# A change to a kernel

A Trainium2 kernel in raw Bass. Each change is traced through the code before it is run; then its result is given, and at the end why.

## The inputs

From the reference program:

~~~python
D_MODEL = 1024
BATCH = 1
SEQ = 256
DEPTH = 1
D_MIX = D_MODEL
D_CONV = D_MIX // 2
CONV_GROUPS = 8
D_GLA = D_MIX - D_CONV
GLA_HEADS = 4
HEAD_V = D_GLA // GLA_HEADS
HEAD_K = HEAD_V // 2
D_GLA_K = GLA_HEADS * HEAD_K
GATE_RANK = 16
GATE_NORMALIZER = 16.0
CHUNK = 64
D_FF = 2816
CONV_WIDTH = 3
EPS = 1e-6
SPLIT_SIZES = (D_CONV, D_CONV, D_CONV,
               D_GLA_K, D_GLA_K, D_GLA, D_GLA,
               GATE_RANK, GATE_RANK)
D_IN = sum(SPLIT_SIZES)
QBLK = 128
P_DIM = 256
MLA_HEADS = 8
Q_LORA = 256
KV_LORA = 128
NOPE_D = 64
ROPE_D = 32
V_D = 64
ROPE_THETA = 10000.0
ML_HEADS = 4
ML_HD = 128
ML_W = ML_HEADS * ML_HD
CONV_K = 4
MIX_W = MLA_HEADS * V_D + ML_W
IN_W = Q_LORA + KV_LORA + ROPE_D + ML_W + ML_W + ML_HEADS + ML_HEADS
N_GROUPS = 4
EXPERTS_PER_GROUP = 8
N_EXPERTS = N_GROUPS * EXPERTS_PER_GROUP
TOP_K = 2
D_EXPERT = 256
MOE_BLK = 128
_drawn_inputs = setup_inputs
def setup_inputs(seed=0):
    out = dict(first_inputs(seed))
    for name, value in second_inputs(seed + 1).items():
        if name != "x":
            out[name + "_2"] = value
    return out
def setup_inputs(seed=0):
    import zlib
    import numpy as np
    out = dict(_drawn_inputs(seed))
    spreads = {}
    factors = {'gate_bias_fwd': 2.871,
     'gate_bias_bwd': 2.804,
     'q_norm_g_2': 8.0,
     'kv_norm_g_2': 7.984,
     'conv_b_2': 3.882,
     'b_igate_2': 64.0,
     'mh_norm_g_2': 13.791,
     'ml_skip_2': 24.863,
     'b_router_group_2': 64.0,
     'b_router_expert_2': 42.057,
     'norm_ple_g_2': 64.0,
     'norm_ffn_g_2': 6.189}
    for name, (base, spread) in spreads.items():
        noise = np.random.default_rng([zlib.crc32(name.encode()), seed]).standard_normal(out[name].shape)
        drawn = base * np.exp(spread * noise) if base else spread * noise
        out[name] = jnp.asarray(drawn.astype(out[name].dtype))
    for name, factor in factors.items():
        out[name] = (out[name] * factor).astype(out[name].dtype)
    return out
~~~

## The kernel

This version passes the check below. Parts that the changes do not touch are left out, as marked.

~~~python
from contextlib import ExitStack
import numpy as np
import concourse.bass as bass
from concourse import mybir
F32 = mybir.dt.float32
F32R = mybir.dt.float32r
BF16 = mybir.dt.bfloat16
I32 = mybir.dt.int32
ALU = mybir.AluOpType
ACT = mybir.ActivationFunctionType
AX = mybir.AxisListType.X
P = 128
SEQ = 256
TB = SEQ // P
D = 1024
KD = D // P
EPS = 1e-6
# ... lines 18 to 23 left out
NT = D_FF // P
NPAIR = NT // 2
# ... lines 26 to 35 left out
COLS = 4
CAP = P // COLS
# ... lines 38 to 42 left out
UNIT = 4096
# ... lines 44 to 47 left out
ROWS = (("norm_mix_pre", 8), ("norm_ffn_pre", 8), ("conv_a", 12), ("gate_bias_fwd", 2), ("gate_bias_bwd", 2),
        ("gla_head_norm", 1), ("norm_mix_g_2", 8), ("q_norm_g_2", 2), ("kv_norm_g_2", 1), ("conv_w_2", 16),
        ("conv_b_2", 4), ("mh_norm_g_2", 4), ("ml_skip_2", 4), ("norm_ffn_g_2", 8), ("norm_ple_g_2", 8))
def build(nc, a, out):
    with ExitStack() as ctx:
        sems = {}
        STEPS = {
            "pe_mix1": (("lr_done", 1), ("q_done", 1), ("pre_done", 2), ("k_done", 1), ("v_done", 2), ("gc_done", 2),
                        ("scores_done", 4), ("kot_done", 2), ("gv_done", 2), ("kv_done", 3), ("gb_done", 2),
                        ("o_done", 2), ("go_done", 2), ("onT_done", 2)),
            "pe_mix2": (("icol_done", 1), ("c_done", 2), ("if_done", 1), ("kr_done", 1), ("xm_done", 2), ("cT_done", 2),
                        ("z2_done", 2), ("qa_done", 4), ("ka_done", 4), ("v2_done", 2), ("gT_done", 1), ("negM_done", 2),
                        ("mq_done", 2), ("mk_done", 2), ("mv_done", 2)),
            "pe_route": (("hmT_done", 2), ("y2_done", 2), ("logits_done", 1), ("pT_done", 1), ("rank_done", 1)),
            "act_mix1": (("lr_ready", 1), ("q_ready", 1), ("ln_ready", 1), ("k_ready", 1), ("v_ready", 2),
                         ("exp_ready", 4), ("gc_ready", 2), ("kot_ready", 2), ("gb_ready", 2),
                         ("osq_ready", 1), ("ostd_ready", 1), ("sgo_ready", 2)),
            "act_mix2": (("cstd_ready", 1), ("gln_ready", 1), ("cs_ready", 2), ("xm_ready", 2), ("sz_ready", 2),
# ... lines 66 to 83 left out
        def sig(name):
            name = shared[name][0] if name in shared else name
            if name not in sems:
                sems[name] = ctx.enter_context(nc.semaphore(name))
            return sems[name]
        def sb(name, shape, dt=F32):
            return ctx.enter_context(nc.sbuf_tensor(name, shape, dt))
        ps = ctx.enter_context(nc.psum_tensor("ps", [P, 8, 512], F32))
        x_tok = sb("x_tok", [P, TB, D])
        hh_at = -(-nc.sbuf_base // 32) * 32
        hh = sb("hh", [P, 2 * TB * D])
        hn = hh[:, 0:TB * D].rearrange("p (b d) -> p b d", b=TB)
        hT = hh[:, TB * D:2 * TB * D].rearrange("p (k t) -> p k t", k=KD)
        W_at = -(-nc.sbuf_base // 32) * 32
        W = sb("W", [P, SLOTS * UNIT])
        junk_at = -(-nc.sbuf_base // 32) * 32
        junk = sb("junk", [P, D])
        gbc = sb("gbc", [P, D])
        ident = sb("ident", [P, P])
        ones = sb("ones", [P, P])
        zb = sb("zb", [P, 512], BF16)
        mask2 = sb("mask2", [P, 2, P])
        epsc = sb("epsc", [P, 1])
        prow = sb("prow", [P, P])
        par = sb("par", [P, P])
        stat = sb("stat", [P, 64])
        small = sb("small", [P, 48])
        cw = sb("cw", [P, 132])[:]
# ... lines 112 to 130 left out
        def v3(t, a_):
            return t.rearrange("p (a b) -> p a b", a=a_)
# ... lines 133 to 176 left out
        invrow = take(32)
        wif = v3(take(64), KD)
        cwp = [take(12) for _ in range(2)]
# ... lines 180 to 188 left out
        frow3 = hn[0:44, 0, 0:3 * P].rearrange("r (t c) -> r t c", t=3)
# ... lines 190 to 192 left out
        uact = [v3(take(512), 2) for _ in range(2)]
        gact = [v3(take(512), 2) for _ in range(2)]
        cgt = [v3(take(512), 2) for _ in range(2)]
        cvt = [v3(take(512), 2) for _ in range(2)]
        KEEP = off[0]
        assert (arena_at // 4 + KEEP) % 8 == 0
        w_up_hl = [v4(t, 4, KD) for t in split_pair("w_up", arena_at, KEEP, 4096)]
# ... lines 200 to 205 stand in the diff
        sinT = take(256)
        region = take(1536)
        krw = v3(region[:, 0:256], KD)
        uqw = region[:, 256:768].rearrange("p (k h c) -> p k h c", k=2, h=A_HEADS)
# ... lines 210 to 285 left out
        def par_c(name, i, n=1):
            c = col[name] + i
            return par[:, c:c + n]
# ... lines 289 to 317 left out
        U = [W[:, s * UNIT:(s + 1) * UNIT].rearrange("p (k g n) -> p k g n", k=KD, g=2) for s in (2, 3)]
        DN = [W[:, 4 * UNIT + s * 2048:4 * UNIT + (s + 1) * 2048].rearrange("p (i n) -> p i n", i=2) for s in (0, 1)]
        KV_AT = (((5, 0), (1, 0), (5, 256)), ((0, 0), (6, 0), (0, 256)))
# ... lines 321 to 483 left out
        def _(act):
            def link(ins, count=[0]):
                count[0] += 1
                ins.then_inc(sig("act_chain"), 1)
                act.wait_ge(sig("act_chain"), count[0])
            act.dma_start(prow[0:NROW, :], a["rows"]).then_inc(sig("rows_landed"), 16)
            act.dma_start(frow3, a["conv_ffn"][0].rearrange("t (r c) -> r t c", c=P)).then_inc(sig("frow_landed"), 16)
            def norm(r, halves=range(TB)):
                for b in halves:
                    if r == 0:
                        act.wait_ge(sig("x_landed"), 32)
                    else:
                        act.wait_ge(sig("x_ready"), 2 * (r - 1) + b + 1)
                    link(act.activation(junk[:], x_tok[:, b, :], ACT.Square, scale=D ** -0.5,
                                        accum_out=stat[:, 4 * r + b:4 * r + b + 1]))
                    if r == 0 and b == 0:
# ... lines 500 to 513 stand in the diff
            for j in range(4):
                b, h = divmod(j, 2)
                act.wait_ge(sig("hT_ready"), j + 1)
                o = (slice(None), slice(4 * h, 4 * h + 4), slice(b * P, b * P + P))
                act.copy(h1[0][o], hT[o]).then_inc(sig("h1_high"), 1)
            def round_panel(n, chunks=range(4)):
# ... lines 520 to 522 left out
                for c in chunks:
                    act.copy(piece(panel_hl(n)[0], n, c), piece(panel(n), n, c)).then_inc(sig("dense_high"), 1)
            round_panel(0)
            act.wait_ge(sig("lr_done"), at("lr_done", 1))
            act.copy(lr[0:48], ps[0:48, 2, 0:SEQ]).then_inc(sig("lr_ready"), 1)
            round_panel(1)
            act.wait_ge(sig("q_done"), at("q_done", 1))
            act.mul(qT, ps[:, 3, :], 0.125).then_inc(sig("q_ready"), 1)
# ... lines 531 to 533 left out
            act.activation(t1, t1, ACT.Ln, bias=1.0).then_inc(sig("ln_ready"), 1)
            act.wait_ge(sig("k_done"), at("k_done", 1))
            act.copy(kT, ps[:, 6, :]).then_inc(sig("k_ready"), 1)
            round_panel(2)
            for b in range(TB):
                act.wait_ge(sig("v_done"), at("v_done", b + 1))
                act.copy(v_tok[:, b, :], ps[:, (7, 2)[b], :]).then_inc(sig("v_ready"), 1)
            act.wait_ge(sig("cum_ready"), at("cum_ready", 1))
            act.activation(E1, cum, ACT.Exp, scale=1.0 / 16).then_inc(sig("exp_ready"), 1)
            act.activation(E2, cum, ACT.Exp, scale=-1.0 / 16).then_inc(sig("exp_ready"), 1)
            act.activation(dec, tot, ACT.Exp, scale=1.0 / 16).then_inc(sig("exp_ready"), 1)
            act.wait_ge(sig("rest_ready"), 1)
            act.activation(tmp, tmp, ACT.Exp, scale=1.0 / 16).then_inc(sig("exp_ready"), 1)
            round_panel(3)
            for h in range(2):
                act.wait_ge(sig("gc_done"), at("gc_done", h + 1))
                act.copy(gcT[:, 2 * h:2 * h + 2, :], ps[:, 3 + h, :]).then_inc(sig("gc_ready"), 1)
            round_panel(4)
            for b in range(TB):
                act.wait_ge(sig("kot_done"), at("kot_done", b + 1))
                act.copy(kot[:, b], ps[:, b, :]).then_inc(sig("kot_ready"), 1)
            round_panel(5)
            for h in range(2):
                act.wait_ge(sig("gb_done"), at("gb_done", h + 1))
                act.copy(gbT[:, 2 * h:2 * h + 2, :], ps[:, 2 + h, :]).then_inc(sig("gb_ready"), 1)
            round_panel(6, (0, 1))
            act.wait_ge(sig("o_done"), at("o_done", 2))
            act.activation(osq, ps[:, 6:8, :], ACT.Square).then_inc(sig("osq_ready"), 1)
            act.wait_ge(sig("ya_ready"), at("ya_ready", 1))
            act.copy(y1[0][:, 0:4, :], yT[:, 0:4, :]).then_inc(sig("y1_high"), 1)
            act.wait_ge(sig("oms_ready"), at("oms_ready", 1))
            act.activation(stat[:, 28:36], stat[:, 20:28], ACT.Sqrt, scale=1.0 / P, bias=epsc[:]).then_inc(sig("ostd_ready"), 1)
            round_panel(6, (2, 3))
# ... lines 567 to 572 stand in the diff
                act.wait_ge(sig("yb_ready"), at("yb_ready", b + 1))
# ... lines 574 to 594 stand in the diff
                act.wait_ge(sig("up_used"), p * 4 + 4)
                act.wait_ge(sig("cw_ready"), p + 1)
                if not (isinstance(p, int) and p == 0):
                    act.wait_ge(sig("uact_ready"), p)
# ... lines 599 to 605 stand in the diff
                    if not (isinstance(p, int) and p == 0):
                        act.wait_ge(sig("down_used"), p * 2 + i)
                    act.copy(w_dn_hl[0][:, i], DN[q][:, i]).then_inc(sig("down_high"), 1)
                act.wait_ge(sig("tap_done"), p * 8 + 9)
                act.activation(gact[q], cgt[q], ACT.Silu).then_inc(sig("gact_ready"), 1)
                act.wait_ge(sig("uact_ready"), p + 2)
                act.copy(uact_hl[0][:, q], uact[q]).then_inc(sig("uact_high"), 1)
            act.wait_ge(sig("x_ready"), 2)
            split_up(0, 0, 0)
            conv_mlp(0, 0, 0)
            with act.Fori(0, NPAIR // 2 - 1) as i:
# ... lines 617 to 625 stand in the diff
                    c = 48 + 2 * b + (o > 0)
                    link(act.activation(junk[:, 0:n], ps[:, 2 + b, o:o + n], ACT.Square, scale=float(n) ** -0.5,
                                        accum_out=stat[:, c:c + 1]))
            act.activation(stat[:, 48:52], stat[:, 48:52], ACT.Sqrt, bias=epsc[:]).then_inc(sig("cstd_ready"), 1)
            act.wait_ge(sig("gz_ready"), at("gz_ready", 2))
            link(act.activation(gat[0:4, 2, :], gat[0:4, 1, :], ACT.Abs))
            link(act.activation(gat[0:4, 2, :], gat[0:4, 2, :], ACT.Exp, scale=-1.0))
            act.activation(gat[0:4, 2, :], gat[0:4, 2, :], ACT.Ln, bias=1.0).then_inc(sig("gln_ready"), 1)
            act.wait_ge(sig("ang_ready"), 1)
            act.activation(cosT[64:96, :], cosT[64:96, :], ACT.Sin).then_inc(sig("cs_ready"), 1)
            act.activation(sinT[64:96, :], sinT[64:96, :], ACT.Sin, scale=sgn[64:96, :]).then_inc(sig("cs_ready"), 1)
            for h in range(2):
                act.wait_ge(sig("xm_done"), at("xm_done", h + 1))
                act.copy(xmT[:, 2 * h:2 * h + 2, 3:259], v3(ps[:, 6 + h, :], 2)).then_inc(sig("xm_ready"), 1)
            for h in range(2):
                act.wait_ge(sig("z2_done"), at("z2_done", h + 1))
                act.activation(szT[:, 2 * h:2 * h + 2, :], v3(ps[:, 2 + h, :], 2), ACT.Silu).then_inc(sig("sz_ready"), 1)
            for h in range(M_HEADS):
                act.wait_ge(sig("conv2_done"), at("conv2_done", h + 1))
                act.activation(xcT[:, h, :], xcT[:, h, :], ACT.Silu, bias=par_c("conv_b_2", h)).then_inc(sig("xc_ready"), 1)
            for hp in range(4):
                act.wait_ge(sig("qa_done"), at("qa_done", hp + 1))
                act.copy(qTa[0:64, 2 * hp:2 * hp + 2, :], v3(ps[0:64, 2 * (hp % 2), :], 2)).then_inc(sig("qn_ready"), 1)
            for hp in range(4):
                act.wait_ge(sig("ka_done"), at("ka_done", hp + 1))
                act.copy(kTa[0:64, 2 * hp:2 * hp + 2, :], v3(ps[0:64, 4 + hp, :], 2)).then_inc(sig("kn_ready"), 1)
            for b in range(TB):
                act.wait_ge(sig("v2_done"), at("v2_done", b + 1))
                act.copy(v2[:, b, :], ps[:, b, :]).then_inc(sig("v2_ready"), 1)
            act.wait_ge(sig("ucol_ready"), at("ucol_ready", 1))
            act.activation(ufl, ufl, ACT.Exp, scale=-1.0).then_inc(sig("floor_ready"), 1)
# ... lines 657 to 668 left out
            for i in range(2 * 4 + 2):
                if i < 8:
# ... lines 671 to 673 left out
                    for hh in range(2):
                        act.activation(sP[i % 2][:, hh, 0:nk], sP[i % 2][:, hh, 0:nk], ACT.Exp,
                                       bias=amx[i % 2][:, hh:hh + 1], accum_out=asum[i % 2][:, hh:hh + 1])\
# ... lines 677 to 719 left out
            for b in range(TB):
                act.wait_ge(sig("rple_ready"), b + 1)
                for half in range(2):
                    act.wait_ge(sig("pg_done"), 2 * b + half + 1)
                    act.activation(sgate[:, b, 512 * half:512 * half + 512], ps[:, 4 + 2 * b + half, :],
                                   ACT.Sigmoid, scale=stat[:, 18 + b:19 + b]).then_inc(sig("sgate_ready"), 1)
                act.activation(small[:, 42:43], epsc[:], ACT.Sqrt).then_inc(sig("table_ready"), 1)
                for half in range(2):
                    act.wait_ge(sig("xo_ready"), 2 * b + half + 1)
                    o = (slice(None), b, slice(512 * half, 512 * half + 512))
                    act.activation(junk[:, 512 * half:512 * half + 512], x_tok[o], ACT.Square, scale=D ** -0.5,
                                   accum_out=small[:, 34 + 2 * b + half:35 + 2 * b + half]).then_inc(sig("xsq_ready"), 1)
                act.wait_ge(sig("ms_ready"), b + 1)
                act.activation(stat[:, 22 + b:23 + b], small[:, 38 + b:39 + b], ACT.Sqrt,
                               bias=epsc[:]).then_inc(sig("fstd_ready"), 1)
        @block.vector
        def _(dve):
            def link(ins, count=[0]):
                count[0] += 1
                ins.then_inc(sig("dve_chain"), 1)
                dve.wait_ge(sig("dve_chain"), count[0])
            dve.wait_ge(sig("par_done"), 1)
            link(dve.tensor_copy(par[:, 0:NROW], ps[:, 7, 0:NROW]))
            for t in range(3):
                dve.tensor_copy(cw.rearrange("p (r g i t) -> p t g r i", g=2, i=2, t=3)[:, t],
                                ps[:, 7, 128 + 44 * t:172 + 44 * t].rearrange("p (g r i) -> p g r i", g=2, i=2)) \
                   .then_inc(sig("params_out"), 1)
            def norm(r, gain):
                for b in range(TB):
                    std = stat[:, 4 * r + 2 + b:4 * r + 3 + b]
                    dve.wait_ge(sig("std_ready"), 2 * r + b + 1)
                    link(dve.reciprocal(std, std))
                    dve.tensor_scalar(hn[:, b, :], x_tok[:, b, :], stat[:, 4 * r + 2 + b:4 * r + 3 + b], None,
                                      ALU.mult).then_inc(sig("hn_ready"), 1)
                for j in range(4):
                    b, h = divmod(j, 2)
                    dve.wait_ge(sig("hT_done"), 4 * r + j + 1)
                    dve.tensor_tensor(hT[:, 4 * h:4 * h + 4, b * P:(b + 1) * P],
# ... lines 758 to 772 stand in the diff
                o = (slice(None), slice(4 * h, 4 * h + 4), slice(b * P, b * P + P))
                dve.wait_ge(sig("h1_high"), j + 1)
                dve.tensor_tensor(h1[1][o], hT[o], h1[0][o].bitcast(F32), ALU.subtract).then_inc(sig("h1_low"), 1)
            def remainder(n, chunks=range(4)):
                for c in chunks:
                    dve.wait_ge(sig("dense_high"), 4 * n + c + 1)
                    dve.tensor_tensor(piece(panel_hl(n)[1], n, c), piece(panel(n), n, c),
                                      piece(panel_hl(n)[0], n, c).bitcast(F32), ALU.subtract).then_inc(sig("dense_low"), 1)
            remainder(0)
            remainder(1)
            for d, name in enumerate(("gate_bias_fwd", "gate_bias_bwd")):
                dve.wait_ge(sig("pre_done"), at("pre_done", d + 1))
                dve.tensor_tensor(v3(zz[:, d, :], 2), v3(ps[:, 4 + d, :], 2),
                                  par_c(name, 0, 2).unsqueeze(2).broadcast_to([P, 2, SEQ]), ALU.add).then_inc(sig("z_ready"), 1)
            dve.wait_ge(sig("z_ready"), at("z_ready", 2))
            dve.wait_ge(sig("ln_ready"), at("ln_ready", 1))
            link(dve.scalar_tensor_tensor(la, zz, 0.0, t1, ALU.min, ALU.subtract))
# ... lines 790 to 795 left out
            dve.tensor_tensor(v3(tmp[:, 0, :], 8), totf[:, 0:8].unsqueeze(2).broadcast_to([P, 8, CH]),
                              v3(cum[:, 0, :], 8), ALU.subtract).then_inc(sig("rest_half"), 1)
            link(dve.tensor_tensor(tmp[:, 1, :], cum[:, 1, :], la[:, 1, :], ALU.subtract))
            dve.tensor_tensor(v3(cum[:, 1, :], 8), totf[:, 8:16].unsqueeze(2).broadcast_to([P, 8, CH]),
                              v3(tmp[:, 1, :], 8), ALU.subtract).then_inc(sig("cum_ready"), 1)
            dve.wait_ge(sig("rest_half"), at("rest_half", 1))
            dve.sem_inc(sig("rest_ready"), 1)
# ... lines 803 to 827 left out
            for k in range(3):
                dve.wait_ge(sig("kv_done"), at("kv_done", 3))
                for d in range(2):
                    bank, o = KV_AT[d][k]
# ... lines 832 to 859 left out
            dve.tensor_reduce(stat[:, 20:28], v3(osq.rearrange("p a t -> p (a t)"), 8), AX, ALU.add).then_inc(sig("oms_ready"), 1)
            dve.wait_ge(sig("y1_high"), 1)
            dve.tensor_tensor(y1[1][:, 0:4, :], yT[:, 0:4, :], y1[0][:, 0:4, :].bitcast(F32), ALU.subtract).then_inc(sig("y1_low"), 1)
            dve.wait_ge(sig("ostd_ready"), at("ostd_ready", 1))
            link(dve.reciprocal(stat[:, 28:36], stat[:, 28:36]))
            for b in range(TB):
                dve.tensor_tensor(on[:, b, :].rearrange("p (j h c) -> p h j c", j=2, h=2), o_ps(b),
                                  v4(stat[:, 28:36], 2, 2)[:, :, b, :].unsqueeze(3).broadcast_to([P, 2, 2, P]),
# ... lines 868 to 870 left out
            for b in range(TB):
                dve.wait_ge(sig("onT_done"), at("onT_done", b + 1))
                dve.scalar_tensor_tensor(yT[:, 4:8, b * P:(b + 1) * P], v3(ps[:, b, :], 4), par_c("gla_head_norm", 0),
                                         sgo[:, :, b * P:(b + 1) * P], ALU.mult, ALU.mult).then_inc(sig("yb_ready"), 1)
            remainder(7, (0, 1))
            for b in range(TB):
                o = (slice(None), slice(4, 8), slice(b * P, b * P + P))
# ... lines 878 to 894 stand in the diff
                    split_up(p + 1, 1 - q)
                if not (isinstance(p, int) and p == 0):
                    dve.wait_ge(sig("tap_done"), p * 8 + 1)
                dve.tensor_copy(cwp[q], cw[:, bass.ds(p * 12, 12)]).then_inc(sig("cw_ready"), 1)
                dve.wait_ge(sig("centre_done"), p * 4 + 4)
                dve.wait_ge(sig("cw_ready"), p + 1)
                for side in range(2):
# ... lines 902 to 908 stand in the diff
                                o, s = c[:, i, 0:255], u[:, 1:256]
                            dve.scalar_tensor_tensor(o, s, w, o, ALU.mult, ALU.add).then_inc(sig("tap_done"), 1)
                    dve.wait_ge(sig("tap_done"), p * 8 + 5 + 4 * side)
                for i in range(2):
                    dve.wait_ge(sig("down_high"), p * 2 + i + 1)
                    dve.tensor_tensor(w_dn_hl[1][:, i], DN[q][:, i], w_dn_hl[0][:, i].bitcast(F32),
                                      ALU.subtract).then_inc(sig("down_low"), 1)
                dve.wait_ge(sig("gact_ready"), p + 1)
                dve.tensor_tensor(uact[q], gact[q], cvt[q], ALU.mult).then_inc(sig("uact_ready"), 1)
                dve.wait_ge(sig("uact_ready"), p + 2)
                dve.wait_ge(sig("uact_high"), p + 1)
                dve.tensor_tensor(uact_hl[1][:, q], uact[q], uact_hl[0][:, q].bitcast(F32), ALU.subtract)\
                   .then_inc(sig("uact_low"), 1)
            dve.wait_ge(sig("params_out"), 3)
            dve.sem_inc(sig("tap_done"), 1)
            dve.sem_inc(sig("uact_ready"), 1)
            split_up(0, 0)
            conv_mlp(0, 0, 0)
            with dve.Fori(0, NPAIR // 2 - 1) as i:
# ... lines 928 to 936 stand in the diff
            dve.tensor_copy(icol[R0:R1], ps[R0:R1, 7, 0:1]).then_inc(sig("icol_ready"), 1)
            dve.wait_ge(sig("icol_ready"), at("icol_ready", 1))
            link(dve.tensor_copy(ang[R0:R1, :], posi[R0:R1, :].bitcast(I32)))
            link(dve.tensor_scalar(ang[R0:R1, :], ang[R0:R1, :], icol[R0:R1], None, ALU.mult))
# ... lines 941 to 945 left out
            for dst, turn in ((sinT, 0.0), (cosT, 0.25)):
                t = dst[R0:R1, :]
                link(dve.tensor_scalar(t, ang[R0:R1, :], float(1 / TWO_PI), turn, ALU.mult, ALU.add))
                link(dve.tensor_scalar(t, t, MAGIC, MAGIC, ALU.add, ALU.subtract))
# ... lines 950 to 954 left out
            dve.sem_inc(sig("ang_ready"), 1)
# ... lines 956 to 963 left out
            dve.wait_ge(sig("if_done"), at("if_done", 1))
# ... lines 965 to 1004 left out
            for hp in range(4):
                dve.wait_ge(sig("qa_done"), at("qa_done", hp + 1))
                bank = 2 * (hp % 2)
# ... lines 1008 to 1153 left out
            def dve_step(n, g, r):
# ... lines 1155 to 1159 left out
                scale = stat[:, 14:16].unsqueeze(2).broadcast_to([P, 2, COLS * CAP])
# ... lines 1161 to 1196 left out
            for b in range(TB):
                for half in range(2):
# ... lines 1199 to 1201 left out
                    dve.tensor_tensor(x_tok[o], x_tok[o], sgate[o], ALU.add).then_inc(sig("xo_ready"), 1)
# ... lines 1203 to 1208 left out
                for o in ((slice(0, D),), (slice(0, 512), slice(512, D)))[b]:
                    dve.scalar_tensor_tensor(hn[:, b, o], x_tok[:, b, o], stat[:, 22 + b:23 + b], gbc[:, o],
                                             ALU.mult, ALU.mult).then_inc(sig("out_ready"), 1)
        @block.tensor
        def _(pe):
            pe.wait_ge(sig("ident_ready"), 1)
            pe.wait_ge(sig("rows_landed"), 16)
            pe.transpose(ps[:, 7, 0:NROW], prow[0:NROW, :], ident[0:NROW, 0:NROW])
            pe.wait_ge(sig("frow_landed"), 16)
            for t in range(3):
                last = pe.transpose(ps[:, 7, 128 + 44 * t:172 + 44 * t], frow3[:, t, :], ident[0:44, 0:44])
            last.then_inc(sig("par_done"), 1)
            def norm(r):
                for j in range(4):
                    b, h = divmod(j, 2)
                    pe.wait_ge(sig("hn_ready"), 2 * r + b + 1)
                    if j >= 2:
                        pe.wait_ge(sig("hT_ready"), 4 * r + j - 1)
                    for k in range(4):
# ... lines 1228 to 1233 stand in the diff
                return pe.matmul(o, lhs[1], rhs[0], start=False, stop=last_k, skip_group_check=True)
            def project_T(n, tile, bank, signal):
                for i in range(2):
                    pe.wait_ge(sig("dense_low"), 4 * n + tile + i + 1)
                    o = slice((tile + i) * P, (tile + i + 1) * P)
                    for k in range(KD):
                        last = product(ps[:, bank, 256 * i:256 * i + 256], [t[:, k, o] for t in panel_hl(n)],
                                       [t[:, k, :] for t in h1], k == 0, k == KD - 1)
                last.then_inc(sig(signal), 1)
            norm(0)
            pe.wait_ge(sig("params_out"), 3)
            pe.wait_ge(sig("wlr_landed"), 16)
            for k in range(KD):
                last = pe.matmul(ps[0:48, 2, 0:SEQ], wlr[:, k, :], hT[:, k, :], start=(k == 0), stop=(k == KD - 1))
# ... lines 1248 to 1292 left out
            for k in range(3):
                for d in range(2):
                    c = (k, 3 - k)[d]
                    b, r = c // 2, 64 * (c % 2)
                    bank, o = KV_AT[d][k]
# ... lines 1298 to 1327 left out
            for b in range(TB):
                pe.wait_ge(sig("on_ready"), at("on_ready", b + 1))
                for h in range(HEADS):
                    last = pe.transpose(ps[:, b, h * P:(h + 1) * P], on[:, b, h * P:(h + 1) * P], ident[:])
# ... lines 1332 to 1340 left out
            for b in range(TB):
                pe.wait_ge(sig("y1_low"), b + 2)
                for half in range(2):
                    for k in range(4, KD):
                        pe.wait_ge(sig("dense_low"), 4 * (6 + half) + k // 2 + 1)
# ... lines 1346 to 1352 stand in the diff
            def up(p, q):
                if not (isinstance(p, int) and p == 0):
# ... lines 1355 to 1362 stand in the diff
                pe.wait_ge(sig("uact_low"), p + 1)
                for i in range(2):
                    pe.wait_ge(sig("down_low"), p * 2 + i + 1)
                    for b in range(TB):
                        for half in range(2):
                            last = product(ps[:, 4 + 2 * b + half, :], [t[:, q, i, b * P:(b + 1) * P] for t in uact_hl],
# ... lines 1369 to 1397 stand in the diff
                last.then_inc(sig("c_done"), 1)
            for n in range(2):
                for k in range(KD):
                    last = pe.matmul(ps[0:4, 5, 256 * n:256 * n + 256], wif[:, k, 4 * n:4 * n + 4], hT[:, k, :],
                                     start=(k == 0), stop=(k == KD - 1))
            last.then_inc(sig("if_done"), 1)
            pe.wait_ge(sig("krw_ready"), 2)
            for n in range(2):
                for k in range(KD):
                    w = wA[:, k, C2_KR:C2_KR + ROPE] if n == 0 else krw[:, k, :]
                    last = pe.matmul(ps[64:96, 4, 256 * n:256 * n + 256], w, hT[:, k, :], start=(k == 0), stop=(k == KD - 1))
            last.then_inc(sig("kr_done"), 1)
            pe.wait_ge(sig("kr_done"), at("kr_done", 1))
            pe.sem_inc(sig("a2_used"), 1)
# ... lines 1412 to 1420 left out
            tiles(PAN[0], (6, 7), hT, "xm_done")
            pe.wait_ge(sig("xm_done"), at("xm_done", 2))
            pe.sem_inc(sig("xm_used"), 1)
            pe.wait_ge(sig("cn_ready"), at("cn_ready", 4))
            for b in range(TB):
                for k in range(3):
                    last = pe.transpose(ps[:, b, k * P:(k + 1) * P], cn[:, b, k * P:(k + 1) * P], ident[:])
                last.then_inc(sig("cT_done"), 1)
# ... lines 1429 to 1431 left out
            pe.sem_inc(sig("zw_used"), 1)
# ... lines 1433 to 1435 left out
            for hp in range(4):
                bank = 2 * (hp % 2)
# ... lines 1438 to 1724 left out
~~~

## The check

Each version is built for the chip and then run in the instruction-level simulator with its race detector on. The run must end, and the outputs must be finite and agree with the reference within bounds. A version can fail by a data race, a semaphore race, a deadlock, NaN or inf, wrong values, a read of memory that it has not written, or a refusal by the build. The simulator fills memory that was never written with NaN and refuses most reads of bytes that still belong to an earlier tile.

## Change 1, to the kernel above

~~~diff
--- before.py
+++ after.py
@@ -200,6 +200,7 @@
         uact_hl = [v4(t, 2, 2) for t in split_pair("uact", arena_at, KEEP + 8192, 1024)]
         hT_hl = [v3(t, KD) for t in split_pair("hT", W_at, 0, 2048)]
         w_dn_hl = [v3(t, 2) for t in split_pair("w_down", W_at, UNIT, 2048)]
+        last_dn = [[t[:, 2 * i].rearrange("p k n -> p (k n)") for i in range(2)] for t in w_up_hl]
         assert KEEP + 8192 + 2048 <= NAR
         off[0] = KEEP
         cosT = take(256)
@@ -500,14 +501,34 @@
                         act.wait_ge(sig("cleared"), 8)
                     act.activation(stat[:, 4 * r + 2 + b:4 * r + 3 + b], stat[:, 4 * r + b:4 * r + b + 1], ACT.Sqrt,
                                    bias=epsc[:]).then_inc(sig("std_ready"), 1)
-            def post_norm(r):
-                for b in range(TB):
-                    act.wait_ge(sig("y_done"), 2 * r + b + 1)
-                    c = 40 + 4 * r + b
-                    link(act.activation(junk[:], ps[:, 4 + 2 * b:6 + 2 * b, :], ACT.Square, scale=D ** -0.5,
-                                        accum_out=stat[:, c:c + 1]))
-                    act.activation(stat[:, c + 2:c + 3], stat[:, c:c + 1], ACT.Sqrt,
-                                   bias=epsc[:]).then_inc(sig("ystd_ready"), 1)
+            def hand_over(r, b):
+                n = 2 * r + b
+                for h in range(2):
+                    if h == 0:
+                        act.wait_ge(sig("y_done"), n + 1)
+                    else:
+                        act.wait_ge(sig("yg_ready"), 2 * n + 1)
+                    act.activation(junk[:, 512 * h:512 * h + 512], ps[:, 4 + 2 * b + h, :], ACT.Square, scale=D ** -0.5,
+                                   accum_out=stat[:, 60 + h:61 + h]).then_inc(sig("ysq_ready"), 1)
+                act.wait_ge(sig("yms_ready"), n + 1)
+                act.activation(stat[:, 42 + 4 * r + b:43 + 4 * r + b], stat[:, 40 + 4 * r + b:41 + 4 * r + b], ACT.Sqrt)\
+                   .then_inc(sig("ystd_ready"), 1)
+                if b == 1 and r == 0:
+                    round_h(0)
+                c = 4 * (r + 1) + b
+                for h in range(2):
+                    act.wait_ge(sig("xh_ready"), 2 * n + h + 1)
+                    act.activation(junk[:, 512 * h:512 * h + 512], x_tok[:, b, 512 * h:512 * h + 512], ACT.Square, scale=D ** -0.5,
+                                   accum_out=stat[:, 62 + h:63 + h]).then_inc(sig("xhsq_ready"), 1)
+                act.wait_ge(sig("xms_ready"), n + 1)
+                act.activation(stat[:, c + 2:c + 3], stat[:, c:c + 1], ACT.Sqrt).then_inc(sig("std_ready"), 1)
+                act.wait_ge(sig("rstd_ready"), n + 1)
+                act.mul(hn[:, b, 512:D], x_tok[:, b, 512:D], stat[:, c + 2:c + 3]).then_inc(sig("hn_half"), 1)
+            def round_h(j):
+                b, h = divmod(j, 2)
+                act.wait_ge(sig("hT_ready"), 4 + j + 1)
+                o = (slice(None), slice(4 * h, 4 * h + 4), slice(b * P, b * P + P))
+                act.copy(hT_hl[0][o], hT[o]).then_inc(sig("hT_high"), 1)
             act.wait_ge(sig("cleared"), 8)
             act.activation(small[:, 47:48], epsc[:], ACT.Sqrt).then_inc(sig("table_ready"), 1)
             norm(0)
@@ -567,6 +588,7 @@
             for h in range(2):
                 act.wait_ge(sig("go_done"), at("go_done", h + 1))
                 act.activation(sgo[:, 2 * h:2 * h + 2, :], ps[:, 4 + h, :], ACT.Silu).then_inc(sig("sgo_ready"), 1)
+            act.activation(small[:, 45:46], epsc[:], ACT.Sqrt).then_inc(sig("table_ready"), 1)
             act.dma_start(gbc[:], a["norm_mix_post"][0:1, :].broadcast_to([P, D])).then_inc(sig("gbc_landed"), 16)
             round_panel(7, (0, 1))
             for b in range(TB):
@@ -574,21 +596,18 @@
                 o = (slice(None), slice(4, 8), slice(b * P, b * P + P))
                 act.copy(y1[0][o], yT[o]).then_inc(sig("y1_high"), 1)
             round_panel(7, (2, 3))
-            post_norm(0)
-            act.wait_ge(sig("x_ready"), 2)
+            for b in range(TB):
+                hand_over(0, b)
             act.dma_start(gbc[:], a["norm_ffn_post"][0:1, :].broadcast_to([P, D])).then_inc(sig("gbc_landed"), 16)
-            norm(1)
-            for j in range(4):
-                b, h = divmod(j, 2)
-                act.wait_ge(sig("hT_ready"), 4 + j + 1)
-                o = (slice(None), slice(4 * h, 4 * h + 4), slice(b * P, b * P + P))
-                act.copy(hT_hl[0][o], hT[o]).then_inc(sig("hT_high"), 1)
+            for j in range(1, 4):
+                round_h(j)
             def split_up(p, q, h):
                 act.wait_ge(sig(f"up_landed{q}"), h * 32 + 32)
                 for c in range(4):
+                    i, g = divmod(c, 2)
                     if not (isinstance(p, int) and p == 0):
                         act.wait_ge(sig("up_used"), p * 4 + c - 3)
-                    act.copy(w_up_hl[0][:, c], U[q][:, :, c // 2, (c % 2) * P:(c % 2 + 1) * P]).then_inc(sig("up_high"), 1)
+                    act.copy(w_up_hl[0][:, c], U[q][:, :, g, i * P:(i + 1) * P]).then_inc(sig("up_high"), 1)
             def conv_mlp(p, q, h, more=True):
                 if more:
                     split_up(p + 1, 1 - q, h + q)
@@ -599,7 +618,7 @@
                 for g, c in ((0, cgt[q]), (1, cvt[q])):
                     for i in range(2):
                         w = cwp[q][:, 6 * g + 3 * i + 1:6 * g + 3 * i + 2]
-                        act.activation(c[:, i, :], ps[:, 2 * q + g, 256 * i:256 * i + 256], ACT.Copy,
+                        act.activation(c[:, i, :], ps[:, 2 * q + i, 256 * g:256 * g + 256], ACT.Copy,
                                        scale=w).then_inc(sig("centre_done"), 1)
                 act.wait_ge(sig(f"down_landed{q}"), h * 16 + 16)
                 for i in range(2):
@@ -617,9 +636,24 @@
                 conv_mlp(i * 2 + 1, 1, i)
                 conv_mlp(i * 2 + 2, 0, i + 1)
             conv_mlp(NPAIR - 2, 1, NPAIR // 2 - 1)
-            conv_mlp(NPAIR - 1, 0, NPAIR // 2, more=False)
-            post_norm(1)
-            norm(2)
+            p = NPAIR - 1
+            act.wait_ge(sig("cw_ready"), p + 1)
+            act.wait_ge(sig("uact_ready"), p)
+            act.wait_ge(sig("down_landed0"), (NPAIR // 2) * 16 + 16)
+            for i in range(2):
+                act.wait_ge(sig("up_used"), p * 4 + 2 * i + 1)
+                act.copy(last_dn[0][i], DN[0][:, i]).then_inc(sig("down_high"), 1)
+                act.wait_ge(sig("up_used"), p * 4 + 2 * i + 2)
+                for g, c in ((0, cgt[0]), (1, cvt[0])):
+                    w = cwp[0][:, 6 * g + 3 * i + 1:6 * g + 3 * i + 2]
+                    act.activation(c[:, i, :], ps[:, i, 256 * g:256 * g + 256], ACT.Copy, scale=w).then_inc(sig("centre_done"), 1)
+                act.wait_ge(sig("tap_done"), p * 8 + 5 + 4 * i)
+                act.activation(gact[0][:, i], cgt[0][:, i], ACT.Silu).then_inc(sig("gact_ready"), 1)
+                act.wait_ge(sig("uact_ready"), p + 2 + i)
+                act.copy(uact_hl[0][:, 0, i], uact[0][:, i]).then_inc(sig("uact_high"), 1)
+            act.activation(small[:, 46:47], epsc[:], ACT.Sqrt).then_inc(sig("table_ready"), 1)
+            for b in range(TB):
+                hand_over(1, b)
             act.wait_ge(sig("c_done"), at("c_done", 2))
             for b in range(TB):
                 for n, o in ((QL, 0), (KVL, QL)):
@@ -758,15 +792,55 @@
                                       ps[:, h, :].rearrange("p (k t) -> p k t", k=4),
                                       par_c(gain, 4 * h, 4).unsqueeze(2).broadcast_to([P, 4, P]),
                                       ALU.mult).then_inc(sig("hT_ready"), 1)
-            def post_norm(r):
+            def turn_out(r, gain, j):
+                b, h = divmod(j, 2)
+                bank = (j, j + 2 * b)[r == 2]
+                dve.wait_ge(sig("hT_done"), 4 * r + j + 1)
+                dve.tensor_tensor(hT[:, 4 * h:4 * h + 4, b * P:(b + 1) * P], v3(ps[:, bank, :], 4),
+                                  par_c(gain, 4 * h, 4).unsqueeze(2).broadcast_to([P, 4, P]), ALU.mult).then_inc(sig("hT_ready"), 1)
+            def hand_over(r, gain):
                 dve.wait_ge(sig("gbc_landed"), 16 * (r + 1))
                 for b in range(TB):
-                    c = 42 + 4 * r + b
-                    dve.wait_ge(sig("ystd_ready"), 2 * r + b + 1)
-                    link(dve.reciprocal(stat[:, c:c + 1], stat[:, c:c + 1]))
-                    link(dve.scalar_tensor_tensor(hn[:, b, :], ps[:, 4 + 2 * b:6 + 2 * b, :].rearrange("p a b -> p (a b)"),
-                                                  stat[:, c:c + 1], gbc[:], ALU.mult, ALU.mult))
-                    dve.tensor_tensor(x_tok[:, b, :], x_tok[:, b, :], hn[:, b, :], ALU.add).then_inc(sig("x_ready"), 1)
+                    n = 2 * r + b
+                    dve.wait_ge(sig("y_done"), n + 1)
+                    for h in (1, 0):
+                        if h == 0:
+                            dve.wait_ge(sig("ysq_ready"), 2 * n + 1)
+                        dve.tensor_tensor(hn[:, b, 512 * h:512 * h + 512], ps[:, 4 + 2 * b + h, :], gbc[:, 512 * h:512 * h + 512],
+                                          ALU.mult).then_inc(sig("yg_ready"), 1)
+                    dve.wait_ge(sig("ysq_ready"), 2 * n + 2)
+                    dve.scalar_tensor_tensor(stat[:, 40 + 4 * r + b:41 + 4 * r + b], stat[:, 60:61], EPS, stat[:, 61:62], ALU.add,
+                                             ALU.add).then_inc(sig("yms_ready"), 1)
+                    if b == 1:
+                        turn_out(r + 1, gain, 0)
+                        turn_out(r + 1, gain, 1)
+                    ry = stat[:, 42 + 4 * r + b:43 + 4 * r + b]
+                    dve.wait_ge(sig("ystd_ready"), n + 1)
+                    link(dve.reciprocal(ry, ry))
+                    dve.wait_ge(sig("yg_ready"), 2 * n + 2)
+                    for h in range(2):
+                        o = (slice(None), b, slice(512 * h, 512 * h + 512))
+                        dve.scalar_tensor_tensor(x_tok[o], hn[o], ry, x_tok[o], ALU.mult, ALU.add).then_inc(sig("xh_ready"), 1)
+                    dve.wait_ge(sig("xh_ready"), 2 * n + 2)
+                    dve.sem_inc(sig("x_ready"), 1)
+                    c = 4 * (r + 1) + b
+                    dve.wait_ge(sig("xhsq_ready"), 2 * n + 2)
+                    dve.scalar_tensor_tensor(stat[:, c:c + 1], stat[:, 62:63], EPS, stat[:, 63:64], ALU.add,
+                                             ALU.add).then_inc(sig("xms_ready"), 1)
+                    if b == 1 and r == 0:
+                        lower_h(0)
+                    dve.wait_ge(sig("std_ready"), 2 * (r + 1) + b + 1)
+                    dve.reciprocal(stat[:, c + 2:c + 3], stat[:, c + 2:c + 3]).then_inc(sig("rstd_ready"), 1)
+                    dve.wait_ge(sig("rstd_ready"), n + 1)
+                    dve.tensor_scalar(hn[:, b, 0:512], x_tok[:, b, 0:512], stat[:, c + 2:c + 3], None,
+                                      ALU.mult).then_inc(sig("hn_ready"), 1)
+                turn_out(r + 1, gain, 2)
+                turn_out(r + 1, gain, 3)
+            def lower_h(j):
+                b, h = divmod(j, 2)
+                o = (slice(None), slice(4 * h, 4 * h + 4), slice(b * P, b * P + P))
+                dve.wait_ge(sig("hT_high"), j + 1)
+                dve.tensor_tensor(hT_hl[1][o], hT[o], hT_hl[0][o].bitcast(F32), ALU.subtract).then_inc(sig("hT_low"), 1)
             norm(0, "norm_mix_pre")
             for j in range(4):
                 b, h = divmod(j, 2)
@@ -878,17 +952,14 @@
                 dve.wait_ge(sig("y1_high"), b + 2)
                 dve.tensor_tensor(y1[1][o], yT[o], y1[0][o].bitcast(F32), ALU.subtract).then_inc(sig("y1_low"), 1)
             remainder(7, (2, 3))
-            post_norm(0)
-            norm(1, "norm_ffn_pre")
-            for j in range(4):
-                b, h = divmod(j, 2)
-                o = (slice(None), slice(4 * h, 4 * h + 4), slice(b * P, b * P + P))
-                dve.wait_ge(sig("hT_high"), j + 1)
-                dve.tensor_tensor(hT_hl[1][o], hT[o], hT_hl[0][o].bitcast(F32), ALU.subtract).then_inc(sig("hT_low"), 1)
+            hand_over(0, "norm_ffn_pre")
+            for j in range(1, 4):
+                lower_h(j)
             def split_up(p, q):
                 for c in range(4):
+                    i, g = divmod(c, 2)
                     dve.wait_ge(sig("up_high"), p * 4 + c + 1)
-                    dve.tensor_tensor(w_up_hl[1][:, c], U[q][:, :, c // 2, (c % 2) * P:(c % 2 + 1) * P],
+                    dve.tensor_tensor(w_up_hl[1][:, c], U[q][:, :, g, i * P:(i + 1) * P],
                                       w_up_hl[0][:, c].bitcast(F32), ALU.subtract).then_inc(sig("up_low"), 1)
             def conv_mlp(p, q, h, more=True):
                 if more:
@@ -902,7 +973,7 @@
                     for g, c in ((0, cgt[q]), (1, cvt[q])):
                         for i in range(2):
                             w = cwp[q][:, 6 * g + 3 * i + 2 * side:6 * g + 3 * i + 2 * side + 1]
-                            u = ps[:, 2 * q + g, 256 * i:256 * i + 256]
+                            u = ps[:, 2 * q + i, 256 * g:256 * g + 256]
                             if side == 0:
                                 o, s = c[:, i, 1:256], u[:, 0:255]
                             else:
@@ -928,9 +999,31 @@
                 conv_mlp(i * 2 + 1, 1, i)
                 conv_mlp(i * 2 + 2, 0, i + 1)
             conv_mlp(NPAIR - 2, 1, NPAIR // 2 - 1)
-            conv_mlp(NPAIR - 1, 0, NPAIR // 2, more=False)
-            post_norm(1)
-            norm(2, "norm_mix_g_2")
+            p = NPAIR - 1
+            dve.wait_ge(sig("tap_done"), p * 8 + 1)
+            dve.tensor_copy(cwp[0], cw[:, p * 12:p * 12 + 12]).then_inc(sig("cw_ready"), 1)
+            dve.wait_ge(sig("cw_ready"), p + 1)
+            for i in range(2):
+                dve.wait_ge(sig("down_high"), p * 2 + i + 1)
+                dve.tensor_tensor(last_dn[1][i], DN[0][:, i], last_dn[0][i].bitcast(F32), ALU.subtract).then_inc(sig("down_low"), 1)
+                dve.wait_ge(sig("centre_done"), p * 4 + 2 * i + 2)
+                for side in range(2):
+                    for g, c in ((0, cgt[0]), (1, cvt[0])):
+                        w = cwp[0][:, 6 * g + 3 * i + 2 * side:6 * g + 3 * i + 2 * side + 1]
+                        u = ps[:, i, 256 * g:256 * g + 256]
+                        if side == 0:
+                            o, s = c[:, i, 1:256], u[:, 0:255]
+                        else:
+                            o, s = c[:, i, 0:255], u[:, 1:256]
+                        dve.scalar_tensor_tensor(o, s, w, o, ALU.mult, ALU.add).then_inc(sig("tap_done"), 1)
+                    dve.wait_ge(sig("tap_done"), p * 8 + 1 + 4 * i + 2 * side + 2)
+                dve.wait_ge(sig("gact_ready"), p + 1 + i)
+                dve.tensor_tensor(uact[0][:, i], gact[0][:, i], cvt[0][:, i], ALU.mult).then_inc(sig("uact_ready"), 1)
+                dve.wait_ge(sig("uact_ready"), p + 2 + i)
+                dve.wait_ge(sig("uact_high"), p + 1 + i)
+                dve.tensor_tensor(uact_hl[1][:, 0, i], uact[0][:, i], uact_hl[0][:, 0, i].bitcast(F32), ALU.subtract)\
+                   .then_inc(sig("uact_low"), 1)
+            hand_over(1, "norm_mix_g_2")
             R0, R1 = 64, 96
             dve.wait_ge(sig("small_landed"), 16 * 9)
             dve.wait_ge(sig("icol_done"), at("icol_done", 1))
@@ -1228,6 +1321,17 @@
                         last = pe.transpose(ps[:, h, k * P:(k + 1) * P], hn[:, b, (4 * h + k) * P:(4 * h + k + 1) * P], ident[:])
                     last.then_inc(sig("hT_done"), 1)
                 pe.wait_ge(sig("hT_ready"), 4 * r + 4)
+            def turn_h(r, b):
+                for h in range(2):
+                    j = 2 * b + h
+                    bank = (j, j + 2 * b)[r == 2]
+                    if h == 0:
+                        pe.wait_ge(sig("hn_ready"), 2 * r + b + 1)
+                    else:
+                        pe.wait_ge(sig("hn_half"), 2 * (r - 1) + b + 1)
+                    for k in range(4):
+                        last = pe.transpose(ps[:, bank, k * P:(k + 1) * P], hn[:, b, (4 * h + k) * P:(4 * h + k + 1) * P], ident[:])
+                    last.then_inc(sig("hT_done"), 1)
             def product(o, lhs, rhs, first, last_k):
                 pe.matmul(o, lhs[0], rhs[0], start=first, stop=False, skip_group_check=True)
                 pe.matmul(o, lhs[0], rhs[1], start=False, stop=False, skip_group_check=True)
@@ -1346,7 +1450,8 @@
                         last = product(ps[:, 4 + 2 * b + half, :], [t[:, k, b * P:(b + 1) * P] for t in y1],
                                        [t[:, k, :] for t in panel_hl(6 + half)], False, k == KD - 1)
                 last.then_inc(sig("y_done"), 1)
-            norm(1)
+            for b in range(TB):
+                turn_h(1, b)
             pe.wait_ge(sig("x_ready"), 2)
             for n in range(4):
                 pe.matmul(ps[:, 4 + n, :], zb[:, 0:P], zb[:], start=True, stop=False, skip_group_check=True)
@@ -1355,8 +1460,11 @@
                     pe.wait_ge(sig("tap_done"), p * 8 - 7)
                 for c in range(4):
                     pe.wait_ge(sig("up_low"), p * 4 + c + 1)
-                    o = ps[:, 2 * q + c // 2, 256 * (c % 2):256 * (c % 2) + 256]
+                    i, g = divmod(c, 2)
+                    o = ps[:, 2 * q + i, 256 * g:256 * g + 256]
                     for k in range(KD):
+                        if isinstance(p, int) and p == 0 and c == 0 and k % 4 == 0:
+                            pe.wait_ge(sig("hT_low"), 3 + k // 4)
                         last = product(o, [t[:, c, k, :] for t in w_up_hl], [t[:, k, :] for t in hT_hl], k == 0, k == KD - 1)
                     last.then_inc(sig("up_used"), 1)
             def down(p, q):
@@ -1369,29 +1477,31 @@
                                            [t[:, i, 512 * half:512 * half + 512] for t in w_dn_hl], False, True)
                     last.then_inc(sig("down_used"), 1)
             pe.sem_inc(sig("down_used"), 1)
-            pe.wait_ge(sig("hT_low"), 4)
             up(0, 0)
             with pe.Fori(0, NPAIR // 2) as i:
                 up(i * 2 + 1, 1)
                 down(i * 2, 0)
                 up(i * 2 + 2, 0)
                 down(i * 2 + 1, 1)
-            pe.wait_ge(sig("uact_low"), NPAIR)
-            pe.wait_ge(sig("down_low"), 2 * NPAIR)
             for b in range(TB):
                 for i in range(2):
+                    pe.wait_ge(sig("uact_low"), NPAIR + i)
+                    pe.wait_ge(sig("down_low"), 2 * (NPAIR - 1) + i + 1)
                     for half in range(2):
                         last = product(ps[:, 4 + 2 * b + half, :], [t[:, 0, i, b * P:(b + 1) * P] for t in uact_hl],
-                                       [t[:, i, 512 * half:512 * half + 512] for t in w_dn_hl], False, True)
+                                       [t[i][:, 512 * half:512 * half + 512] for t in last_dn], False, True)
                 last.then_inc(sig("y_done"), 1)
             pe.wait_ge(sig("y_done"), 4)
             pe.sem_inc(sig("mlp_done"), 2)
-            norm(2)
-            pe.wait_ge(sig("small_landed"), 16 * 9)
-            pe.wait_ge(sig("const2"), 5)
-            pe.matmul(ps[64:96, 7, 0:1], invrow[0:1, :], ones[0:1, 0:1], start=True, stop=True).then_inc(sig("icol_done"), 1)
             pe.wait_ge(sig("a2_landed"), 16)
             for b in range(TB):
+                turn_h(2, b)
+                if b == 1:
+                    pe.wait_ge(sig("small_landed"), 16 * 9)
+                    pe.wait_ge(sig("const2"), 5)
+                    pe.wait_ge(sig("x_ready"), 4)
+                    pe.matmul(ps[64:96, 7, 0:1], invrow[0:1, :], ones[0:1, 0:1], start=True, stop=True).then_inc(sig("icol_done"), 1)
+                pe.wait_ge(sig("hT_ready"), 4 * 2 + 2 * b + 2)
                 for k in range(KD):
                     last = pe.matmul(ps[:, 2 + b, 0:QL + KVL], hT[:, k, b * P:(b + 1) * P], wA[:, k, 0:QL + KVL],
                                      start=(k == 0), stop=(k == KD - 1))
~~~

### Trace

1. The hunks, in order.
   - `last_dn`: `[P, 1024]` views of `w_up_hl` at c=0 and c=2, high and low.
   - ACT `hand_over` and `round_h` replace `post_norm(0)`, `post_norm(1)`, `norm(1)` and `norm(2)`. They use stat 60..63, junk halves, banks 4..7, and new semaphores `yg_ready`, `ysq_ready`, `yms_ready`, `xh_ready`, `xhsq_ready`, `xms_ready`, `rstd_ready` and `hn_half`.
   - Two Sqrt warm-ups write small 45 and 46.
   - `split_up`, `up`, the centre taps and the side taps swap roles: bank 2q+i, column 256g.
   - The last pair (p = NPAIR-1) is unrolled on ACT, DVE and PE.
   - DVE gains `turn_out`, `hand_over` and `lower_h`.
   - PE gains `turn_h`; the `hT_low` wait moves into `up`; the c matmuls interleave with `turn_h(2, b)`; the `a2_landed` wait moves up.

2. `last_dn` shapes. `v4(t, 4, KD)` gives [P, 4, 8, 128], so `t[:, 2 * i]` flattens to 1024, equal to `DN[0][:, i]`. PE indexes `t[i][:, 512 * half:...]` for high and low, matching `product`. The shapes agree.

3. Bank sharing in `hand_over`. Can ACT and DVE meet in one bank? For n=0 ACT squares bank 4 after `y_done` 1, while DVE starts with h=1, bank 5. DVE takes bank 4 only after `ysq_ready` 2n+1 = 1; ACT takes bank 5 only after `yg_ready` 2n+1 = 1. PE meanwhile writes banks 6 and 7 for b=1. For n=3 the values are 7 and 7. The Trainium skill's PSUM page makes even read against read on one bank × quadrant a collision; these crossed waits keep the two engines apart.

4. Reuse of stat 60..63 and junk. ACT rewrites 60 at n=1: has DVE read it? ACT passes `yms_ready` 1 at n=0, which follows that read; 62 and 63 are likewise closed by `xms_ready`. junk[0:512] is written by the y square, then by the x square; between them `yms_ready` depends on `ysq_ready` 2n+2, so the earlier write has completed. Value: both halves scaled by D**-0.5, plus EPS, then Sqrt without bias, equals the former sqrt(mean + eps). Result columns are 42, 43, 46, 47 and 6, 7, 10, 11, all distinct.

5. hn hazards. The DVE yg write of hn (r=1) follows PE's transposes because `turn_out(1, ...)` waited `hT_done` 5..8. `xh` reads follow `yg_ready` 2n+2. ACT's `act.mul` into the upper half follows `rstd_ready`, itself after `xh_ready` 2n+2; DVE's write of the lower half follows the same. PE waits `hn_ready` 2r+b+1 = 3, 4, 5, 6 and `hn_half` 1, 2, 3, 4. `norm(0)` left `hn_ready` at 2, so all counts match.

6. A cycle in `hand_over(0)`, b=1? DVE publishes yms, then `turn_out(1, 0)` and `turn_out(1, 1)` wait `hT_done` 5 and 6. PE `turn_h(1, 0)` needs `hn_ready` 3 and `hn_half` 1, issued by DVE and ACT at b=0. ACT does `ystd_ready`, then `round_h(0)` waiting `hT_ready` 5, already provided. DVE then does reciprocal, xh, xms, `lower_h(0)` (`hT_high` 1, already issued), and waits `std_ready` 4, which ACT produces after xms. No loop forms.

7. Turn banks at r=1: 0..3. Bank 0 and 1 readers ended with `yb_ready`, which precedes the `y1_low` 3 that PE waited for. Banks 2 and 3 had their visible ACT copies at `gb_ready`, long earlier on ACT's FIFO, before the `y1_high` behind `y1_low`; other users lie in omitted lines. The zeroing matmuls on banks 4..7 follow `x_ready` 2, behind every `yg` and `ysq`.

8. `up(0, 0)`: the first product of c=0 at k=0 waits `hT_low` 3 and at k=4 waits 4. Rounding order j = (b0,h0), (b0,h1), (b1,h0), (b1,h1): k<4 needs j=0 and 2, hence 3; k≥4 needs all 4. Overwriting bank 0 is safe since `hT_low` 3 is behind `turn_out` 0; bank 1 at c=2 is behind 4.

9. Index swap. c → (i, g); weights `U[q][:, :, g, i*P...]`, output bank 2q+i column 256g, centre and taps read the same place. Two groups share a bank sequentially; per the Trainium skill's PSUM page a start clears bits, not data, so g=0's finished sum survives.

10. Last pair: NPAIR = 22/2 = 11, p = 10.
    - `up_used` reaches 40 before it. `last_dn[0][0]` overwrites c=0 after 41, `last_dn[0][1]` overwrites c=2 after 43: both weights consumed. DVE's low copies follow `down_high` 21, 22.
    - Bank i is read after 42 or 44, when PE is on bank 1 or finished with it.
    - `centre_done` 42, 44. `tap_done` starts at 81; DVE waits 83, 85, 87, 89, and ACT waits 85, 89.
    - `gact_ready` 11, 12. `uact_ready` stands at 11, then 12, 13. `uact_high` and `uact_low` 11, 12; PE waits `uact_low` 11, 12 and `down_low` 21, 22.
    - `down_landed0` 96 is six landings, p = 0, 2, ..., 10.

11. The removed `down_used` wait also protected `uact_hl` q=0. Has `down(8, 0)` finished reading? In `conv_mlp(9)` ACT waited `down_used` 9*2+1 = 19 = 1 + 18, so `down(8)` is done. `w_dn_hl` is untouched by the last pair, so `down(9, 1)` keeps its data.

12. `last_dn` keeps the arena beyond KEEP live after `up_used` 44. cosT, sinT, krw and uqw share that space; `mlp_done` is still raised only after `y_done` 4. The gates on the loaders that fill the space are left out, so nothing is decided there.

13. r=2 on PE. `turn_h(2, 0)` uses banks 0 and 1; the c matmul b=0 uses bank 2 after `hT_ready` 10, given by `turn_out` 0 and 1 inside DVE's b=1 trip, which needs nothing from that matmul. `turn_h(2, 1)` uses banks 4 and 5 after `hn_ready` 6. icol on bank 7 follows `x_ready` 4. c b=1 follows `hT_ready` 12, before banks 5 and 4 are reused. The early `a2_landed` wait depends on loader lines left out, and PE raises `mlp_done` before it.

14. Remaining places. gbc is reloaded after ACT passed `rstd_ready` 2, behind all four yg reads. Warm-up targets 45 and 46 lie inside small's 48 columns, and no printed line reads them. `act.mul` with a `[P, 1]` scale is a pointer operand that the Trainium skill's ScalarE page allows. Eight semaphores are added; the total cannot be formed from printed lines.

15. Weighing: no printed line gives a fault. The riskiest new access is writing `last_dn` over live `w_up_hl`, closed on the input side by `up_used` 41 and 43; the residual doubt is the omitted arena loaders. The forecast is that the check is passed.

Verdict before the run: it passes the check (chance of passing: 80 in 100).

### Result

The version failed with a data race.

~~~text
PsumBankConflict: PSUM bank conflict (core 0): DVE READ(ps) and the earlier PE WRITE(ps) both use PSUM bank 7, partitions 64-95, and nothing orders them: the earlier instruction is PE instruction #2109 and engine DVE is only synchronized with PE instructions through #2108.
Prior Instruction I-4313 :  PE Matmult wait:S[x_ready]>=4 out=[dt.float32@ps_set+265728:[[4096, 32], [1, 1]]] in=[dt.float32@ones_set:[[128, 1], [1, 1]], dt.float32@arena_set+712:[[19072, 1], [1, 32]]] start_tensor_calc=True stop_tensor_calc=True tile_size=(32, 32) tile_position=(0, 64)  update:S[pe_mix2]++1
Current Instruction I-2065 : DVE TensorCopy wait:S[pe_mix2]>=1 out=[dt.float32@arena_set+1221319:[[19072, 32], [1, 1]]] in=[dt.float32@ps_set+265728:[[4096, 32], [1, 1]]]  update:S[dve_mix2]++1
~~~

## Trying a fix

The DVE TensorCopy of `icol` read bank 7 after `pe_mix2` >= 1, while the matmul that writes it, PE instruction #2109, was unordered; DVE was synchronized only through #2108. `pe_mix2` is shared, and its table lists `icol_done` 1 before `c_done` 2, so `at("icol_done", 1)` is 1. The change put the icol matmul under `if b == 1` in the c loop, so the increments now come as c b=0, icol, c b=1. Count 1 is therefore c b=0. Swapping only the table entries would make the second c wait pass on the icol increment. A repair can make table and issue order agree: both c groups, then icol. Issuing icol before c b=0 would also hold that group behind `x_ready` 4. No other printed table shows this slip.

~~~diff
--- before.py
+++ after.py
@@ -56,5 +56,5 @@
                         ("scores_done", 4), ("kot_done", 2), ("gv_done", 2), ("kv_done", 3), ("gb_done", 2),
                         ("o_done", 2), ("go_done", 2), ("onT_done", 2)),
-            "pe_mix2": (("icol_done", 1), ("c_done", 2), ("if_done", 1), ("kr_done", 1), ("xm_done", 2), ("cT_done", 2),
+            "pe_mix2": (("c_done", 2), ("icol_done", 1), ("if_done", 1), ("kr_done", 1), ("xm_done", 2), ("cT_done", 2),
                         ("z2_done", 2), ("qa_done", 4), ("ka_done", 4), ("v2_done", 2), ("gT_done", 1), ("negM_done", 2),
                         ("mq_done", 2), ("mk_done", 2), ("mv_done", 2)),
@@ -1497,9 +1497,4 @@
             for b in range(TB):
                 turn_h(2, b)
-                if b == 1:
-                    pe.wait_ge(sig("small_landed"), 16 * 9)
-                    pe.wait_ge(sig("const2"), 5)
-                    pe.wait_ge(sig("x_ready"), 4)
-                    pe.matmul(ps[64:96, 7, 0:1], invrow[0:1, :], ones[0:1, 0:1], start=True, stop=True).then_inc(sig("icol_done"), 1)
                 pe.wait_ge(sig("hT_ready"), 4 * 2 + 2 * b + 2)
                 for k in range(KD):
@@ -1507,4 +1502,8 @@
                                      start=(k == 0), stop=(k == KD - 1))
                 last.then_inc(sig("c_done"), 1)
+            pe.wait_ge(sig("small_landed"), 16 * 9)
+            pe.wait_ge(sig("const2"), 5)
+            pe.wait_ge(sig("x_ready"), 4)
+            pe.matmul(ps[64:96, 7, 0:1], invrow[0:1, :], ones[0:1, 0:1], start=True, stop=True).then_inc(sig("icol_done"), 1)
             for n in range(2):
                 for k in range(KD):
~~~

The increments become c 1, c 2, icol 3, and the table likely gives the same thresholds, so the DVE copy waits for the matmul itself. DVE has issued all its `turn_out` work before that wait, so c b=1 can finish and no cycle forms. Later counts keep their values. The remaining risk is a left-out line that uses a literal count, or another race in the rewritten hand-over that this one hid; both weigh less than the clear count error. Chance of passing: 82 in 100.

The patched version passed the check.

The run confirms the order of table and issue together; it tested neither hunk alone, and the patched version was not run on a chip. The patch cures the fault: the DVE copy now waits for the matmul it reads. It also makes that copy, and the DVE work behind it, wait for both c groups. The kept `x_ready` 4 wait is redundant behind `hT_ready` 12.

## Why change 1 failed

The rule is that a wait on a counter raised only by one engine's compute instructions, like `pe_mix2`, proves, of its increments, only those that reach its value in issue order; the name it was written under proves nothing. It comes from `STEPS` and from `name = shared[name][0] if name in shared else name`. Before the change the icol matmul stood ahead of the c loop, so table and order agreed.

A chip lacks the order too: DVE could copy stale data or, as the Trainium skill's PSUM page states, raise a collision. Whether timing would hide it is not run.

The trace in hindsight. Step 13 stopped short. It says "icol on bank 7 follows `x_ready` 4", which checks only that the write comes after the old readers of bank 7. The read that consumes the new value, behind `dve.wait_ge(sig("icol_done"), at("icol_done", 1))`, was never tested, and the step does not count the increments of `pe_mix2`, which `icol_done` and `c_done` share.

Writing out the increments in the new PE order against the printed table would have shown it. In the failing version ACT's `at("c_done", 2)` still works, since the total is 3 either way. In the patched version that wait is for 2, which both c groups have then reached.

Step 15's "no printed line gives a fault" is therefore false. Step 15 also called the `last_dn` writes the riskiest access; the counts given for them in step 10 do hold.

To carry over. When a change moves an instruction whose increment goes to a counter shared by several named steps, recount the counter in the new issue order against the table of steps, and check each waiter's value.
